# Transformer block: gated-recurrence and retention heads, output projection, convolutional gated FFN

A Trainium2 kernel in Tile, and a series of changes to it. Each change is traced through the code, then its result is given.

The kernel runs four HGRN heads and then four retention heads over four groups of 512 tokens, then the output projection and the FFN, with the projection and FFN products built from F16 pairs. For each head `step` runs a backward sweep over the groups in descending order, woven with the projections of the following step, while the previous head's forward sweep (`sweep2`) and its normalized, transposed store to `mixd` (`sweep2b`) run in ascending order. The partial outputs and queries of a group live in the single-buffered `ou{slot}` and `qf{slot}` tiles, whose slot numbering alternates between even and odd heads. Weight loads and modulation rows are queued in `todo` and issued by `tick`, which runs the computations of the previous tick's loads first. Tile derives the semaphores and the slot releases from the tile accesses, and `issue_after` adds a pure ordering edge.

## The inputs

The reference program's inputs, by name, type and shape:

~~~text
x: float32 [1, 2048, 1024]
c: float32 [1, 1024]
ctx: float32 [1, 256, 1024]
c_ctx: float32 [1024]
w_mod: float32 [1, 1024, 6144]
b_mod: float32 [1, 6144]
norm1_g: float32 [1, 1024]
w_in: float32 [1, 1024, 4608]
hgrn_lb: float32 [2, 2, 512]
hgrn_norm_g: float32 [1, 512]
ret_decay: float32 [1, 2, 4]
ret_norm_g: float32 [1, 512]
w_out: float32 [1, 1024, 1024]
norm2_g: float32 [1, 1024]
w_up: float32 [1, 1024, 5632]
conv_w: float32 [1, 3, 2816]
conv_b: float32 [1, 2816]
w_down: float32 [1, 2816, 1024]
final_g: float32 [1024]
~~~

## The kernel

This version passes the check below. Parts that the changes do not touch are left out, as marked.

~~~python
from contextlib import ExitStack
from itertools import chain
import numpy as np
import concourse.bass as bass
import concourse.tile as tile
from concourse import mybir
F32 = mybir.dt.float32
F16 = mybir.dt.float16
BF16 = mybir.dt.bfloat16
I32 = mybir.dt.int32
U8 = mybir.dt.uint8
AF = mybir.ActivationFunctionType
ALU = mybir.AluOpType
PSUM = bass.MemoryType.PSUM
P = 128
SEQ = 2048
D = 1024
KT = D // P
G = 512
NG = SEQ // G
CT = 256
NH = 4
FF = 2816
NF = FF // P
NJ = NF // 2
NIN = 4608
EPS = 1e-6
WR = 2
KL = 3
B = 32
LEVELS = (1, 2, 4, 8, 16, 32, 64)
V_N1, V_N2, V_LB, V_HN, V_RN, V_BM = 0, 8, 16, 32, 36, 40
NV = 88
KEPT = ("K0", "K1", "Q0", "Q1", "FG", "KTt", "ou0")
BANKS = dict(pj=3, sc=2, tu=3)
BUFS = dict(z=14, vg=7, q=4, wr=2, xs=3, Kl=KL, A=2, gate=NG + 1)
H = G // 2
RING = 10
SEQUENCE = 0, 1, 5, 6, 4, 3, 2
def view(t, off, dims):
    return bass.AP(t.tensor, t.offset + off, [t.ap[0]] + dims)
class Kern:
    def __init__(self, ctx, tc, I, out, dbg=None):
        self.ctx, self.tc, self.nc, self.I, self.out = ctx, tc, tc.nc, I, out
        self.dbg = dbg or {}
        self.mixp = {}
        self.nkq, self.todo, self.loaded = 0, [], []
    def dump(self, name, ap):
        if name in self.dbg:
            self.nc.sync.dma_start(self.dbg[name], ap)
    def rstd(self, pool, ssq, n, count):
        nc = self.nc
        v, y, t = (self.wp.tile([P, 4], F32, tag=f"rs_{a}", bufs=1 + (a == "y"), name="rs_" + a)[:, :n] for a in "vyt")
        nc.gpsimd.tensor_scalar(v, ssq, 1.0 / count, EPS, ALU.mult, ALU.add)
        nc.gpsimd.tensor_tensor(y, v, self.mhalf[:, :n], ALU.pow)
        nc.gpsimd.tensor_tensor(t, y, y, ALU.mult)
        nc.gpsimd.tensor_tensor(t, t, v, ALU.mult)
        nc.gpsimd.tensor_scalar(t, t, -0.5, 1.5, ALU.mult, ALU.add)
        nc.gpsimd.tensor_tensor(y, y, t, ALU.mult)
        return y
    def ps(self, tag, shape, name):
        return self.psum.tile(shape, F32, tag=tag, bufs=BANKS[tag], name=name)
    def mm3(self, ps, lhs, rhs, start, stop):
        mm = self.nc.tensor.matmul
        mm(ps, lhs(0), rhs(0), start=start, stop=False, skip_group_check=True)
        mm(ps, lhs(0), rhs(1), start=False, stop=False, skip_group_check=True)
        mm(ps, lhs(1), rhs(0), start=False, stop=stop, skip_group_check=True)
    def pow2(self, pool, src, n, name):
        nc = self.nc
        t = self.wp.tile([P, n], F32, tag="p2t", bufs=2, name="p2t")
        i = pool.tile([P, n], F32, tag=name + "i", bufs=1, name="p2i")
        s = pool.tile([P, n], F32, tag=name + "s", bufs=2, name="p2s")
# ... lines 73 to 85 left out
    def allmax(self, col, tag="tu"):
        row = self.ps(tag, [1, P], "row")
        self.nc.tensor.matmul(row, col, self.ident, start=True, stop=True, skip_group_check=True)
        m = self.wp.tile([1, 1], F32, tag="allmax", bufs=2, name="allmax")
# ... lines 90 to 93 left out
    def setup(self):
        nc, tc, ctx, I = self.nc, self.tc, self.ctx, self.I
        self.psum = ctx.enter_context(tc.tile_pool(name="psum", bufs=1, space=PSUM))
        self.cp = cp = ctx.enter_context(tc.tile_pool(name="const", bufs=1))
        self.wp = ctx.enter_context(tc.tile_pool(name="weights", bufs=1))
        self.kp = ctx.enter_context(tc.tile_pool(name="kept", bufs=1))
        dp = ctx.enter_context(tc.tile_pool(name="dram", bufs=1, space=bass.MemoryType.DRAM))
        self.mixd = [dp.tile([P, SEQ], F32, name=f"mixd{k}") for k in range(KT)]
        self.x1d = [dp.tile([P, D], F32, name=f"x1d{i}") for i in range(SEQ // P)]
        self.actd = [[dp.tile([P, NJ, 2, G], F16, name=f"actd{m}{t}") for t in range(2)] for m in range(7)]
        self.wdd = {m: dp.tile([P, NJ, G], F32, name=f"wdd{m}") for m in (3, 4, 5, 6)}
        self.mixctx = ExitStack()
        self.mp = self.mixctx.enter_context(tc.tile_pool(name="mix", bufs=1))
        self.ep = ep = self.mixctx.enter_context(tc.tile_pool(name="early", bufs=1, side="right"))
        self.hxd = [[dp.tile([P, 4, 2, H], F16, name=f"hxd{g}{m}") for m in range(7)] for g in range(NG)]
        self.hc = [ep.tile([P, 4, 2, P], F16, name=f"hc{m}") for m in range(7)]
        self.X = {}
        self.ident = cp.tile([P, P], F32, name="ident")
        self.masks = ep.tile([P, 5 * B], U8, name="masks")
        self.mhalf = cp.tile([P, 4], F32, name="mhalf")
        nc.gpsimd.memset(self.mhalf, -0.5)
        self.ones = cp.tile([P, 1], F32, name="ones")
        nc.gpsimd.memset(self.ones, 1.0)
        self.onesq = view(self.ones, 0, [[0, P]])
        self.dqx = cp.tile([P, 2], F32, name="dqx")
        self.xx = cp.tile([P, 1], F32, name="xx")
        self.sv = cp.tile([P, NV], F32, name="sv")
        self.cw = cp.tile([P, 4 * NF], F32, name="cw")
        self.modT = cp.tile([P, 2, 48], F32, name="modT")
        self.ssqB = cp.tile([P, NH, NG], F32, name="ssqB")
        self.lb = ep.tile([P, 2, NH], F32, name="lb")
        self.omlb = ep.tile([P, 2, NH], F32, name="omlb")
        self.silc = ep.tile([P, KT], F32, name="silc")
        self.silb = self.mp.tile([P, KT, B], F32, tag="Tb", bufs=1, name="silb")
        nc.vector.memset(self.silb, 0.0)
        self.sel = ep.tile([P, 2], F32, name="sel")
        mp = self.mp
        sc = mp.tile([2 * KT, P], F32, tag="Kl", bufs=KL, name="s_c")
# ... lines 132 to 137 left out
        s2 = mp.tile([NV, P], F32, tag="Kl", bufs=KL, name="s2")
# ... lines 139 to 145 left out
        s1 = mp.tile([4 * NF, P], F32, tag="Kl", bufs=KL, name="s1")
# ... lines 147 to 157 left out
    def small_vectors(self):
# ... lines 159 to 166 left out
        mf = self.mp.tile([P, 5 * B], F32, tag="Kl", bufs=KL, name="mf")
        nc.gpsimd.dma_start(mf, self.I["masks"])
        nc.vector.tensor_copy(self.masks, mf)
    def lower_bounds(self):
# ... lines 171 to 173 left out
        tmp = self.mp.tile([P, 24], F32, tag="Tb", bufs=1, name="tmp")
# ... lines 175 to 184 left out
    def mod_rows(self, rows, nr, j4):
        nc = self.nc
        if nr == 2:
            rs = self.mp.tile([P, 512], F32, tag="Kl", bufs=KL, name="modrow")
            nc.scalar.copy(rs, rows)
            rows = rs
        ps = self.ps("tu", [P, 4, 2], "modt_ps")
        for j in range(4):
            sel = self.sel if nr == 2 else self.ones
            nc.tensor.matmul(ps[:, j, :nr], rows[:, j * P:(j + 1) * P], sel, start=True, stop=True, skip_group_check=True)
        o = self.modT[:, :nr, 4 * j4:4 * j4 + 4].rearrange("p d j -> p j d")
        bm = view(self.sv, V_BM + 4 * j4, [[1, 4], [0, nr]])
        nc.vector.tensor_tensor(o, ps[:, :, :nr], bm, ALU.add)
# ... lines 198 to 223 left out
    def mod_later(self, j4):
        nc = self.nc
        wsrc = self.I["w_mod"][0].rearrange("(k p) n -> p k n", p=P)
        st = {}
        def item(k0):
            def load():
                st[k0] = w = [self.slot_tile([P, 512], F32, "q", "wm") for _ in range(2)]
                for kk in range(2):
                    nc.sync.dma_start(w[kk], wsrc[:, k0 + kk, 512 * j4:512 * j4 + 512])
            def comp():
                if k0 == 0:
                    st["acc"] = self.slot_tile([P, 512], F32, "FG", "macc")
                acc, w = st["acc"], st[k0]
                for kk in range(2):
                    c = self.silc[:, k0 + kk:k0 + kk + 1]
                    if k0 + kk == 0:
                        ins = nc.vector.tensor_scalar(acc, w[kk], c, None, ALU.mult)
                    else:
                        ins = nc.vector.scalar_tensor_tensor(acc, w[kk], c, acc, ALU.mult, ALU.add)
                if k0 + 2 == KT:
                    self.mod_rows(acc, 1, j4)
            return load, comp
        return [item(k0) for k0 in range(0, KT, 2)]
    def tick(self, n=2):
        for comp in self.loaded:
            comp()
        now, self.todo = self.todo[:n], self.todo[n:]
        for load, _ in now:
            if load:
                load()
        self.loaded = [c for _, c in now]
    def slot_tile(self, shape, dt, tag, name):
        if tag == "hx":
            return self.ep.tile(shape, dt, tag=tag, bufs=RING, name=name)
        pool = self.wp if tag in ("z", "vg", "q", "wr") else self.kp if tag in KEPT else self.fp if tag[0] in "xy" else self.mp
        return pool.tile(shape, dt, tag=tag, bufs=BUFS.get(tag, 1), name=name)
    def modulation(self, cpool, pool, gain, sc, sh, dqcol, room=1.0):
# ... lines 261 to 263 left out
        A = cpool.tile(shp, F32, name=f"A{dqcol}")
        B = cpool.tile(shp, F32, name=f"B{dqcol}")
        U = pool.tile(shp, F32, tag="ra", bufs=4, name="modu")
        nc.vector.tensor_scalar(U, sc, 1.0, None, ALU.add)
        nc.vector.tensor_tensor(U, U, gain, ALU.mult)
        j = pool.tile(shp, F32, tag="ra", bufs=4, name="modj")
        q = pool.tile([P, 2], F32, tag="wdq", bufs=4, name="modq")
# ... lines 271 to 274 left out
        if dqcol:
            sb = pool.tile([P, 1], F32, tag="edge", bufs=2, name="sumb")
# ... lines 277 to 293 left out
    def norm_rows(self, g, xn):
        nc = self.nc
        nt = len(xn)
        if g == NG - 1:
            self.junk = self.mp.tile([P, 512], F16, tag="qf3", bufs=1, name="junk")
        sq = self.mp.tile([P, 4, 2], F32, tag="sq8", bufs=2, name="sq8")
# ... lines 300 to 305 left out
        ssq = self.mp.tile([P, 4], F32, tag="ssq", bufs=2, name="ssq")
# ... lines 307 to 315 left out
    def transposed(self, xn, k, bank):
        tp = self.ps(bank, [P, G], "tp")
        for i, x in enumerate(xn):
            self.nc.tensor.transpose(tp[:, i * P:(i + 1) * P], x[k // 4][:, k % 4 * P:(k % 4 + 1) * P], self.ident)
        return tp[:, :len(xn) * P]
    def first_blocks(self, g, xn, places, bank, early=0):
# ... lines 322 to 324 left out
        X = self.hc if g is None else [None] * 7
        if g is not None:
            self.X[g] = X
        def pair(m, k, v, eng):
            if X[m] is None:
                X[m] = self.slot_tile([P, 4, 2, H], F16, "hx", "hx")
# ... lines 331 to 336 left out
        for k in range(4):
            for r in range(2):
# ... lines 339 to 342 left out
                A, B = (v[:, which, kk:kk + 1] for v in (A, B))
# ... lines 344 to 373 left out
        def piece(tag, size, i, st):
            if not st:
                st.append(self.slot_tile([P, size], F32, tag, name))
            return st[0][:, i * G // parts:(i + 1) * G // parts]
# ... lines 378 to 390 left out
    def features(self, h, g, ms=SEQUENCE):
        if g in self.X:
            return self.X.pop(g)
        X = [None] * 7
# ... lines 395 to 454 left out
        def kept(o, ps, f):
            if lin[f] is None:
                nc.scalar.copy(o, ps)
            else:
                nc.scalar.activation(o, ps, AF.Copy, scale=lin[f])
# ... lines 460 to 484 left out
    def whole(self, c, s):
        if s is None:
            return c
        self.last = self.nc.vector.tensor_tensor(s, c, s, ALU.add)
        return s
    def scaled(self, o, c, s, dq):
        if s is None:
            self.nc.scalar.activation(o, c, AF.Copy, scale=dq)
        else:
            self.nc.vector.scalar_tensor_tensor(o, c, dq, s, ALU.mult, ALU.add)
    def head_unit(self, mm, shape, evac, lin=(None, None), first=False):
        n = int(np.prod(shape[1:]))
        ct = self.mp.tile([P, 2, H], F32, tag="ct", bufs=2, name="ct")
        cb = self.mp.tile([P, H], F32, tag="cb", bufs=2, name="cb")
        temps = [ct[:, 0, :n], ct[:, 1, :n], cb[:, :n]]
        if len(shape) == 3:
            temps = [v.rearrange("p (c t) -> p c t", t=P) for v in temps]
        return self.unit(mm, shape, ("pj", "pj"), temps, evac, lin, first)
    def fm(self, W, X, n):
        def mm(ps, m, start, stop=True, w=None):
            w = W[m if w is None else w]
            for k in range(4):
                self.mm3(ps, lambda q: w[:, q, k], lambda q: X[m][:, k, q], start and k == 0, stop and k == 3)
        return mm, [P, n]
    def tm(self, W, X, n):
        def mm(ps, m, start, stop=True, w=None):
            w = W[m if w is None else w]
            for i in range(n // P):
                for k in range(4):
                    self.mm3(ps[:, i], lambda q: X[m][:, k, q, i * P:(i + 1) * P], lambda q: w[:, q, k],
                             start and i == 0 and k == 0, stop and i == n // P - 1 and k == 3)
        return mm, [P, n // P, P]
    def single(self, mm, shape, dq, out):
        nc = self.nc
        n = int(np.prod(shape[1:]))
        s = self.mp.tile([P, H], F32, tag="cb", bufs=2, name="cs")[:, :n]
        if len(shape) == 3:
            s = s.rearrange("p (c t) -> p c t", t=P)
        pa = self.ps("pj", shape, "pa")
        mm(pa, 0, True)
        nc.scalar.activation(s, pa, AF.Copy, scale=dq)
        yield
        pb = self.ps("pj", shape, "pb")
        mm(pb, 4, True, False, 0)
        yield
        mm(pb, 2, False, True, 1)
        nc.vector.scalar_tensor_tensor(out(1), pb, dq, s, ALU.mult, ALU.add)
        yield
        mm(pa, 1, False)
        nc.scalar.activation(out(0), pa, AF.Copy, scale=dq)
        yield
    def pair_blocks(self, raws, W, s, neg):
        nc = self.nc
        def emit(m, v):
            sc = neg if m == 3 else s
            nc.scalar.activation(W[m][:, 0], v, AF.Copy, scale=sc)
            nc.vector.scalar_tensor_tensor(W[m][:, 1], v, sc, W[m][:, 0], ALU.mult, ALU.subtract)
        blocks = [r[:, 4 * c:4 * c + 4] for r in raws for c in range(2)]
        yield from self.left_blocks(blocks, emit, nc.gpsimd.tensor_tensor)
    def scales(self, total, dqx, tag):
        nc, kp = self.nc, self.kp
        s, i = self.pow2(self.wp, total, 1, "w")
        neg = kp.tile([P, 1], F32, tag="neg", bufs=2, name="neg")
        nc.vector.tensor_scalar(neg, s, -1.0, None, ALU.mult)
        dq = kp.tile([P, 1], F32, tag=tag, bufs=2, name="dq")
# ... lines 550 to 554 left out
    def head_weights(self, h):
# ... lines 556 to 565 left out
        for nm, tag, cols in want:
            raws, st = [], {}
            def load(cols=cols, raws=raws, tag="ou2" if h == 0 and nm == "q" else "wr"):
                for c in cols:
                    raws.append(self.slot_tile([P, KT, P], F32, tag, "raw"))
                    nc.sync.dma_start(raws[-1], src[:, :, c:c + P])
            def start(nm=nm, tag=tag, raws=raws, st=st):
                n = len(raws)
                w = [self.slot_tile([P, 2, 4, P], F16, tag, "w_" + nm) for _ in range(7 if n == 2 else 2)]
                ssq = self.kp.tile([P, n], F32, tag=f"ssqw{n}", bufs=2, name="ssqw")
# ... lines 576 to 589 left out
            def more(st=st):
                next(st["steps"], None)
                next(st["steps"], None)
# ... lines 593 to 596 left out
    def kq_tiles(self):
        self.nkq = 1 - self.nkq
        return [self.slot_tile([P, 2, G], F32, f"{a}{self.nkq}", a) for a in "KQ"]
# ... lines 600 to 602 left out
        def evac(d, half, c, s):
            nc.scalar.activation(FG[:, d, half * n // 2:(half + 1) * n // 2], self.whole(c, s), AF.Sigmoid, scale=dq)
# ... lines 605 to 608 left out
    def totals(self, T, T2):
        tv = T.rearrange("p d (b two) -> p d b two", two=2)
        self.nc.vector.tensor_tensor(T2, tv[:, :, :, 0], tv[:, :, :, 1], ALU.mult)
        return T2
    def hg_context(self, pool, h, W, st):
        nc = self.nc
        n = CT
        FG = self.slot_tile([P, 2 * 2 * CT], F32, "KTt", "cFG")
        T = FG[:, :2 * n].rearrange("p (d t) -> p d t", d=2)
        yield from self.decay_gates(T, self.hc, h, n, W)
        KK = pool.tile([P, 2, n], F32, tag="A", bufs=2, name="cKK")
        nc.vector.tensor_scalar(KK, T, -1.0, 1.0, ALU.mult, ALU.add)
        w, dq = W["vg"]
        V = pool.tile([P, 2, P], F32, tag="Kl", bufs=KL, name="cV")
        yield from self.single(*self.tm(w, self.hc, P), dq, lambda half: V[:, half:half + 1])
        Tc = pool.tile([P, 2, 2], F32, tag="T128", bufs=2, name="cT128")
        o = 2 * n
        for lv in LEVELS:
# ... lines 627 to 631 left out
            T = self.totals(T, Tc if lv == 64 else FG[:, o:o + n // lv].rearrange("p (d t) -> p d t", d=2))
# ... lines 633 to 638 left out
        KTt = pool.tile([P, 2, 2, P], F32, tag="Kl", bufs=KL, name="cKT")
# ... lines 640 to 647 left out
    def context_states(self, pool, st, up, dec):
        nc = self.nc
        for d, order in ((0, (0, 1)), (1, (1, 0))):
            s0 = pool.tile([P, P], F32, tag=f"S{d}", bufs=3 - d, name="cs0")
            s1 = pool.tile([P, P], F32, tag=f"S{d}", bufs=3 - d, name="cs1")
# ... lines 653 to 655 left out
    def gate_tile(self):
        return self.mp.tile([P, G], F32, tag="gate", bufs=NG + 1, name="gate")
    def hg_proj(self, pool, h, g, W, pr, cur, first=False):
        nc = self.nc
        X = self.features(h, g)
        FG = self.slot_tile([P, 2, G], F32, "FG", "FG")
        yield from self.decay_gates(FG, X, h, G, W, first)
        qs = pool.tile([P, G], F32, tag="qs", bufs=1, name="qs")
        w, dq = W["q"]
        yield from self.single(*self.fm(w, X, H), dq, lambda half: qs[:, half * H:(half + 1) * H])
        K, Q = self.kq_tiles()
# ... lines 667 to 669 left out
        ks = pool.tile([P, G], F32, tag="Kl", bufs=KL, name="ks")
        nc.gpsimd.tensor_tensor(ks, K[:, 0], K[:, 1], ALU.add)
        V = pool.tile([P, 4, P], F32, tag="V", bufs=2, name="V")
# ... lines 673 to 682 left out
    def hg_sweep1(self, pool, h, g, slot, pr, st):
        nc = self.nc
        FG, K, Q, qs, ks, V, gate = (pr[n] for n in ("FG", "K", "Q", "qs", "ks", "V", "gate"))
        A = pool.tile([P, 4, P], F32, tag="A", bufs=2, name="A")
        Ad = pool.tile([P, 4, B], F32, tag="Ad", bufs=1, name="Ad")
# ... lines 688 to 693 left out
        T = FG
        T128 = pool.tile([P, 2, 4], F32, tag=f"T128_{slot}", bufs=1, name="T128")
        for li, lv in enumerate(LEVELS):
            nb = G // (2 * lv)
            near = 2 * lv <= B
            if near:
                Kl = pool.tile([P, G], F32, tag="Kl", bufs=KL, name="Kl")
# ... lines 701 to 715 left out
            T = self.totals(T, T128 if lv == 64 else
                            pool.tile([P, 2, nb], F32, tag="Ta" if lv in (1, 4, 16) else "Tb", bufs=1, name="T2"))
# ... lines 718 to 748 left out
        for i, c in enumerate((3, 2, 1, 0)):
            nc.tensor.matmul(op[:, c], A[:, c], V[:, c], start=(i == 0), stop=False, skip_group_check=True)
            nc.tensor.matmul(op[:, c], Q[:, 0, c * P:(c + 1) * P], Sb, start=False, stop=(i == 3), skip_group_check=True)
            S2 = KTt[:, 0, c] if c else pool.tile([P, P], F32, tag="S1", bufs=2, name="Sb")
# ... lines 753 to 759 left out
    def slot_tiles(self, slot):
        return (self.slot_tile([P, 2, G], F32, f"ou{slot}", "ou"),
                self.mp.tile([P, G], F32, tag=f"qf{slot}", bufs=1, name="qf"))
    def fwd_state(self, pool, st, r, tag):
        nc = self.nc
        o2 = self.ps("tu", [P, 4, P], "o2")
        Sf = st["Sf"]
        for c in range(4):
            nc.tensor.matmul(o2[:, c], r["qf"][:, c * P:(c + 1) * P], Sf, start=True, stop=True, skip_group_check=True)
            S2 = r["Uf"][:, c] if c < 3 else pool.tile([P, P], F32, tag="S0", bufs=3, name="Sf")
            nc.vector.scalar_tensor_tensor(S2, Sf, r["T128"][:, 0, c:c + 1], r["Uf"][:, c], ALU.mult, ALU.add)
            Sf = S2
        st["Sf"] = Sf
        return o2
    def head_out(self, pool, o, scr):
        nc = self.nc
        ssq = pool.tile([P, 4], F32, tag="ossq", bufs=2, name="ossq")
        for c in range(4):
            nc.scalar.activation(scr, o[:, c], AF.Square, accum_out=ssq[:, c:c + 1])
        return self.rstd(pool, ssq, 4, P)
    def head_transpose(self, o):
        nc = self.nc
        tp = self.ps("tu", [P, 4, P], "otp")
        for c in range(4):
            nc.tensor.transpose(tp[:, c], o[:, c], self.ident)
        return tp
    def hg_sweep2(self, pool, h, g, st):
# ... lines 787 to 792 left out
        r["rs"] = self.head_out(pool, o, r["qf"][:, :P])
    def hg_sweep2b(self, pool, h, g, st):
        nc = self.nc
        r = st["grp"][g]
        nc.vector.tensor_tensor(r["op"], r["op"], view(r["rs"], 0, [[1, 4], [0, P]]), ALU.mult)
        tp = self.head_transpose(r["op"])
        m = r["qf"] if h < NH - 1 else pool.tile([P, G], F32, tag="Kl", bufs=KL, name="m")
        nc.scalar.copy(m, tp.rearrange("p c t -> p (c t)"))
        nc.scalar.dma_start(self.mixd[h][:, g * G:(g + 1) * G], m)
    def weave(self, main, filler, n_main, n_fill):
        done = 0
        for j, _ in enumerate(main):
            while filler is not None and done * n_main < (j + 1) * n_fill:
                done += 1
                if next(filler, self) is self:
                    filler = None
        for _ in filler or ():
            pass
    def step(self, h, i, W, cur, prev, pr):
        pool = self.mp
        g = NG - 1 - i
        slot = i if h % 2 == 0 else NG - 1 - i
        hg, hgp = h < NH, h - 1 < NH
        if h < 2 * NH:
            main = (self.hg_sweep1 if hg else self.ret_sweep1)(pool, h % NH, g, slot, pr, cur)
        else:
            main = iter(())
        if prev is not None:
            (self.hg_sweep2 if hgp else self.ret_sweep2)(pool, (h - 1) % NH, i, prev)
        for j in range(3):
            next(main, None)
            yield
            if i == 0 and j == (1 if hg else 0) and h < 2 * NH:
                yield from (self.hg_context if hg else self.ret_context)(pool, h % NH, W, cur)
        if h or i:
            self.tick(self.n_tick)
        if prev is not None:
            (self.hg_sweep2b if hgp else self.ret_sweep2b)(pool, (h - 1) % NH, i, prev)
        yield from main
        if h or i:
            self.tick(self.n_tick)
    def heads(self):
        nc, pool = self.nc, self.mp
        W, items = self.W0, self.items0
        self.mod_first()
        items[5][0]()
        place = [self.gate_tile() for _ in range(4)]
        xc = self.load_rows(None, place)
        self.norm_rows(NG - 1, self.x3)
        for _, comp in items[:4]:
            comp()
        self.lower_bounds()
        self.mod1 = self.modulation(self.ep, pool, view(self.sv, V_N1, [[0, 2], [1, 8]]), self.modT[:, :, 8:16],
                                    self.modT[:, :, 0:8], 0, 1.3)
        ftags = "Kl", "Kl", "qf0", "qf1", "K0", "Q0"
        for _ in self.first_blocks(NG - 1, self.x3, self.places(ftags, "ftmp"), "pj", 1):
            pass
        for _, comp in items[4:]:
# ... lines 851 to 863 left out
        for s in range(4 * 2 * NH):
            h, i = divmod(s, NG)
            hn, inn = divmod(s + 1, NG)
            if i == 0:
                if h < 2 * NH - 1:
                    Wn, items = self.head_weights(h + 1)
                    n = -(-len(items) // 6)
                    if NH <= h < 2 * NH - 1:
                        mods = [it for c in ((4, 5, 6), (7, 8, 9), (10, 11))[h - NH] for it in self.mod_later(c)]
                        pairs = [items[k:k + 2] for k in range(0, len(items), 2)]
                        none = [(None, lambda: None)] * 2
                        items = []
                        while pairs or mods:
                            items += (pairs.pop(0) if pairs else none) + (mods[:2] or none)
                            mods = mods[2:]
                        n = 4
                    self.todo += items
                else:
                    items = self.out_weights()
                    self.todo += items[:5]
                    n = 1
                self.n_tick = n
            if i == NG - 1:
                while self.todo or self.loaded:
                    self.tick(4)
                if h == 2 * NH - 1:
                    self.todo += items[5:]
            blocks = None
            if s == 0:
# ... lines 893 to 916 left out
    def ret_consts(self):
# ... lines 918 to 920 left out
        tmp = self.mp.tile([P, 44], F32, tag="Tb", bufs=1, name="tmp")
# ... lines 922 to 936 left out
        self.Dm = cp.tile([P, NH, P], F32, name="Dm")
        self.qd = cp.tile([P, 2, NH], F32, name="qd")
        self.kd = cp.tile([P, 2, NH], F32, name="kd")
        self.cd = cp.tile([P, 2, NH], F32, name="cd")
        nc.scalar.activation(self.cd, lg.rearrange("p (d h) -> p d h", d=2), AF.Exp, scale=float(P))
        ramp = self.mp.tile([P, 4, P], F32, tag="Kl", bufs=KL, name="ramp")
# ... lines 943 to 945 left out
        e = self.mp.tile([P, 2, P], F32, tag="Kl", bufs=KL, name="re")
# ... lines 947 to 954 left out
    def ret_increments(self, h, kT, V, Kt):
        nc = self.nc
        n = Kt.shape[2]
        kp = self.ps("tu", [P, n, P], "rkp")
        for c in range(n):
            nc.tensor.transpose(kp[:, c], kT[:, c * P:(c + 1) * P], self.ident)
        for d in range(2):
            nc.scalar.activation(Kt[:, d], kp, AF.Copy, scale=self.kd[:, d, h:h + 1])
        yield
        ups = []
        for c0 in range(0, n, 2):
            up = self.ps("tu", [P, 2, 2, P], "rup")
            for c in range(2):
                for d in range(2):
                    nc.tensor.matmul(up[:, c, d], Kt[:, d, c0 + c], V[:, c0 + c], start=True, stop=True, skip_group_check=True)
            ups.append(up)
        yield
        return ups
    def ret_context(self, pool, h, W, st):
        nc = self.nc
        t = pool.tile([P, 2 * CT], F32, tag="qs", bufs=1, name="rckv")
# ... lines 976 to 980 left out
        (up,) = yield from self.ret_increments(h, kT, V, pool.tile([P, 2, 2, P], F32, tag="Kl", bufs=KL, name="rcK"))
        self.context_states(pool, st, lambda d, c: up[:, c, d], lambda d, c: self.cd[:, d, h:h + 1])
        yield
    def silu_bound(self, h, g, gate):
        junk = self.mp.tile([P, G], F16, tag="cb", bufs=2, name="junk")
        self.nc.scalar.activation(junk, gate.rearrange("p c t -> p (c t)"), AF.Square, accum_out=self.ssqB[:, h, g:g + 1])
    def ret_gate(self, h, g, W, cur):
        nc = self.nc
        w, dq = W["g"]
        X = self.features(NH + h, g, (0, 4, 2, 1))
        cur["sg"][g] = gate = self.gate_tile().rearrange("p (c t) -> p c t", t=P)
        yield from self.single(*self.tm(w, X, H), dq, lambda half: gate[:, 2 * half:2 * half + 2])
        nc.scalar.activation(gate, gate, AF.Silu)
        self.silu_bound(h, g, gate)
    def ret_proj(self, pool, h, g, W, pr, cur):
        nc = self.nc
        X = self.features(NH + h, g)
        qk, pt = self.kq_tiles()
        cos = pool.tile([P, G], F32, tag="Ta", bufs=1, name="cos")
        sin = pool.tile([P, G], F32, tag="Kl", bufs=KL, name="sin")
        for i, r in enumerate((cos, sin)):
            nc.scalar.dma_start(r, self.I["rope"][:, i, g * G:(g + 1) * G])
        w, dq = W["z"]
        if "dqk" not in W:
            W["dqk"] = self.kp.tile([P, 1], F32, tag="dqk", bufs=2, name="dqk")
            nc.vector.tensor_scalar(W["dqk"], dq, P ** -0.5, None, ALU.mult)
        def kq(f, half, c, s):
            self.scaled(qk[:, 1 - f, half * H:(half + 1) * H], c, s, dq if f else W["dqk"])
        yield from self.head_unit(*self.fm(w, X, H), kq, (W["dqk"], dq))
        for b in range(4):
            nc.scalar.dma_start(pt[32 * b:32 * b + 32], qk[32 * (b ^ 1):32 * (b ^ 1) + 32])
        V = pool.tile([P, 4, P], F32, tag="V", bufs=2, name="rV")
        if h < NH - 1:
# ... lines 1014 to 1023 left out
            self.silu_bound(h, g, gate)
            cur["sg"][g] = gate
        else:
            w, dqv = W["v"]
            yield from self.single(*self.tm(w, X, H), dqv, lambda half: V[:, 2 * half:2 * half + 2])
        nc.gpsimd.tensor_tensor(pt, pt, view(sin, 0, [[0, 2], [1, G]]), ALU.mult)
        with self.tc.issue_after(self.last.ins):
            nc.vector.tensor_tensor(qk, qk, view(cos, 0, [[0, 2], [1, G]]), ALU.mult)
        nc.vector.tensor_tensor(qk, qk, pt, ALU.add)
        pr.update(qk=qk, V=V)
    def ret_sweep1(self, pool, h, g, slot, pr, st):
        nc = self.nc
        qk, V = pr["qk"], pr["V"]
        sc = self.ps("sc", [P, 4, P], "rsc")
        for c in range(4):
            cs = slice(c * P, (c + 1) * P)
            nc.tensor.matmul(sc[:, c], qk[:, 1, cs], qk[:, 0, cs], start=True, stop=True, skip_group_check=True)
        A = pool.tile([P, 4, P], F32, tag="A", bufs=2, name="rA")
        nc.vector.tensor_tensor(A, sc, view(self.Dm, h * P, [[0, 4], [1, P]]), ALU.mult)
        yield
        Kt = self.slot_tile([P, 2, 4, P], F32, "KTt", "Kt")
        ups = yield from self.ret_increments(h, qk[:, 1], V, Kt)
        ou, qf = self.slot_tiles(slot)
        nc.scalar.copy(qf, qk[:, 0])
        Uf = ou[:, 1].rearrange("p (c t) -> p c t", t=P)
        for i in range(2):
            nc.scalar.copy(Uf[:, 2 * i:2 * i + 2], ups[i][:, :, 0])
        op = self.ps("sc", [P, 4, P], "rop")
        for c in range(4):
            nc.tensor.matmul(op[:, c], A[:, c], V[:, c], start=True, stop=True, skip_group_check=True)
        opart = ou[:, 0].rearrange("p (c t) -> p c t", t=P)
        nc.scalar.copy(opart, op)
        yield
        ob = self.ps("sc", [P, 4, P], "rob")
        Sb = st["Sb"]
        for c in (3, 2, 1, 0):
            nc.tensor.matmul(ob[:, c], qk[:, 0, c * P:(c + 1) * P], Sb, start=True, stop=True, skip_group_check=True)
            S2 = Kt[:, 0, c] if c else pool.tile([P, P], F32, tag="S1", bufs=2, name="rSb")
            nc.vector.scalar_tensor_tensor(S2, Sb, self.cd[:, 1, h:h + 1], ups[c // 2][:, c % 2, 1], ALU.mult, ALU.add)
            Sb = S2
            yield
        st["Sb"] = Sb
        nc.vector.scalar_tensor_tensor(opart, ob, self.qd[:, 1, h:h + 1], opart, ALU.mult, ALU.add)
        st["grp"][g] = dict(qf=qf, Uf=Uf, T128=view(self.cd, h, [[NH, 2], [0, 4]]), op=opart)
    def ret_sweep2(self, pool, h, g, st):
        nc = self.nc
# ... lines 1070 to 1073 left out
        r["rs"] = self.head_out(pool, o, r["qf"][:, :P])
    def ret_sweep2b(self, pool, h, g, st):
        nc = self.nc
        r = st["grp"][g]
        for c in range(4):
            nc.vector.scalar_tensor_tensor(r["op"][:, c], r["op"][:, c], r["rs"][:, c:c + 1], st["sg"][g][:, c], ALU.mult, ALU.mult)
        tp = self.head_transpose(r["op"])
        m = pool.tile([P, G], F32, tag="Kl", bufs=KL, name="m")
        nc.scalar.copy(m, tp.rearrange("p c t -> p (c t)"))
        nc.scalar.dma_start(self.mixd[4 + h][:, g * G:(g + 1) * G], m)
    def broadcast_cols(self, dtile, dst, j0):
        nc = self.nc
        for half in range(2):
            ps = self.ps("tu", [P, 4, P], "bc")
            for j in range(4):
                d = dtile(j)
                nc.vector.tensor_scalar(d, self.ident, self.modT[:, 0, j0 + 4 * half + j:j0 + 4 * half + j + 1], None, ALU.mult)
                nc.tensor.matmul(ps[:, j], view(self.ones, 0, [[0, P]]), d, start=True, stop=True, skip_group_check=True)
            nc.scalar.copy(dst[:, half * 512:half * 512 + 512], ps.rearrange("p j t -> p (j t)"))
    def out_weights(self):
        nc, I = self.nc, self.I
        self.so = self.cp.tile([P, 2, KT], F32, name="so")
        self.q8 = self.cp.tile([P, KT], F32, name="q8")
        self.wo = [None] * KT
        gain = lambda k: self.sv[:, V_HN + k:V_HN + k + 1]
        raws = {}
        def item(k):
            def load():
                raws[k] = self.wp.tile([P, D], F32, tag="wr", bufs=WR, name="wor")
                nc.sync.dma_start(raws[k], I["w_out"][0, k * P:(k + 1) * P])
            def comp():
                if k == 0:
                    self.g1b = self.slot_tile([P, D], F32, "FG", "g1b")
                    dg = self.mp.tile([P, 2, P], F32, tag="Tb", bufs=1, name="diag")
                    self.broadcast_cols(lambda j: dg[:, j % 2], self.g1b, 16)
                w = self.wo[k] = [self.slot_tile([P, 2, 512], F16, "q" if 2 * k + half < 4 else "z", "wo") for half in range(2)]
                raw = raws[k]
                nc.vector.tensor_tensor(raw, raw, self.g1b, ALU.mult)
                q = self.q8[:, k:k + 1]
                nc.scalar.activation(w[1].rearrange("p a n -> p (a n)"), raw, AF.Square, scale=gain(k), accum_out=q)
                s, i = self.pow2(self.wp, self.allsum(q), 1, "w")
                nc.vector.tensor_copy(self.so[:, 0, k:k + 1], s)
                nc.vector.tensor_copy(self.so[:, 1, k:k + 1], i)
                rk = self.wp.tile([P, 1], F32, tag="rk", bufs=2, name="rk")
                nc.vector.tensor_tensor(rk, s, gain(k), ALU.mult)
                for half in range(2):
                    v = raw[:, half * 512:half * 512 + 512]
                    nc.scalar.activation(w[half][:, 0], v, AF.Copy, scale=rk)
                    nc.vector.scalar_tensor_tensor(w[half][:, 1], v, rk, w[half][:, 0], ALU.mult, ALU.subtract)
            return load, comp
        return [item(k) for k in range(KT)]
    def mixed_pairs(self, g):
        nc, pool = self.nc, self.kp
        q = pool.tile([P, 1], F32, tag="edge", bufs=2, name="q1")
# ... lines 1128 to 1130 left out
        mm = pool.tile([P, 2], F32, tag="tap", bufs=2, name="mm")
# ... lines 1132 to 1134 left out
        smk = pool.tile([P, KT], F32, tag="ra", bufs=4, name="smk")
# ... lines 1136 to 1146 left out
        for k0 in range(0, KT, 2):
            f = self.wp.tile([P, 2, G], F32, tag="wr", bufs=WR, name="mxf")
# ... lines 1149 to 1161 left out
    def out_product(self, g):
# ... lines 1163 to 1165 left out
        for i in range(4):
            xi = x1[i]
            nc.sync.dma_start(xi, I["x"][0, (4 * g + i) * P:(4 * g + i + 1) * P])
            ts = slice(i * P, (i + 1) * P)
            ssq = self.kp.tile([P, 2], F32, tag="ssq", bufs=2, name="ssq2")
            for half in range(2):
                hs = slice(half * 512, half * 512 + 512)
                pp = self.ps("pj", [P, 512], "opp")
                for k in range(KT):
                    self.mm3(pp, lambda j: mp(k)[:, j, ts], lambda j: wo[k][half][:, j], k == 0, k == KT - 1)
                nc.vector.scalar_tensor_tensor(xi[:, hs], pp, io, xi[:, hs], ALU.mult, ALU.add)
                nc.scalar.activation(self.ps("tu", [P, 512], "junk"), xi[:, hs], AF.Square, accum_out=ssq[:, half:half + 1])
            nc.sync.dma_start(self.x1d[4 * g + i], xi)
            nc.gpsimd.tensor_tensor(ssq[:, 0:1], ssq[:, 0:1], ssq[:, 1:2], ALU.add)
            nc.vector.tensor_scalar(xi, xi, self.rstd(self.kp, ssq[:, 0:1], 1, D), None, ALU.mult)
        return [(x[:, :512], x[:, 512:]) for x in x1]
    def modulated(self, f, k, xn):
        A2, B2, _ = self.mod2
        self.nc.scalar.activation(f, self.transposed(xn, k, "sc"), AF.Identity, bias=B2[:, k:k + 1], scale=A2[:, k:k + 1])
    def feat_pair(self, x, v, eng):
        self.nc.scalar.copy(x[:, 0], v)
        eng.tensor_tensor(x[:, 1], v, x[:, 0], ALU.subtract)
    def second_norm_a(self, t, xa):
        place = (2, 4, 0, 3, 1, 5, 6) if t == 0 else (11, 12, 9, 8, 10, 7, 13)
        X = self.feats[t] = [None] * 7
# ... lines 1191 to 1199 left out
    def second_norm_b(self, t, xb):
        nc = self.nc
        X = self.feats[t]
# ... lines 1203 to 1245 left out
    def work(self, n):
        while n and self.bg:
            if next(self.bg[0], self) is self:
                self.bg.pop(0)
            else:
                n -= 1
    def ffn_setup(self):
        nc, cp = self.nc, self.cp
        self.onesb = cp.tile([P, 1], BF16, name="onesb")
# ... lines 1255 to 1270 left out
    def up_weights(self, j, ty):
# ... lines 1272 to 1279 left out
        W = [self.slot_tile([P, 2, 4, P], F16, "z", "w7") for _ in range(7)]
        ssq = kp.tile([P, 2], F32, tag="ssqw2", bufs=2, name="ssqw")
# ... lines 1282 to 1291 left out
        if ty == 0:
            tap = kp.tile([P, 2, 3], F32, tag="taps", bufs=2, name="taps")
            nc.vector.tensor_scalar(tap, view(self.cw, j, [[NJ, 2], [NF, 3]]), dq, None, ALU.mult)
            row = kp.tile([P, 2], F32, tag="row", bufs=2, name="row")
# ... lines 1296 to 1299 left out
        else:
            row = self.rows.pop(j)
            q = kp.tile([P, 2], F32, tag="wdq", bufs=4, name="q")
# ... lines 1303 to 1343 left out
    def gate_evac(self, j, t, act, ends):
# ... lines 1345 to 1347 left out
        def evac(f, half, c, s):
# ... lines 1349 to 1355 left out
            if not ends[f]:
                ends[f][4] = self.kp.tile([P, 4, 2], F32, tag=f"edge{f}", bufs=2, name="edge")
# ... lines 1358 to 1374 left out
        def evac(f, half, c, s):
            c = self.whole(c, s)
            a = act[t][f][:, half * G:half * G + G]
            self.nc.vector.scalar_tensor_tensor(a, c, dq, a, ALU.mult, ALU.mult)
        return evac
    def act_pairs(self, j, t, act):
        nc = self.nc
        s = self.sas[:, j:j + 1]
        def emit(m, v):
            p = self.slot_tile([P, 2, G], F16, "vg", "st")
            nc.scalar.activation(p[:, 0], v, AF.Copy, scale=s)
            nc.vector.scalar_tensor_tensor(p[:, 1], v, s, p[:, 0], ALU.mult, ALU.subtract)
            nc.sync.dma_start(self.actd[m][t][:, j], p)
        blocks = [act[f][:, c * G:c * G + G] for c in range(2) for f in range(2)]
        yield from self.left_blocks(blocks, emit, nc.gpsimd.tensor_tensor)
    def ahead(self, steps):
        next(steps)
        yield
    def ffn_up(self):
        U = self.up_weights(0, 1)
        self.bg.append(self.ahead(U))
        for j in range(NJ):
# ... lines 1397 to 1399 left out
            U = self.up_weights(j + 1, 0)
            for ty in range(2):
                if j + 1 < NJ and ty:
                    self.bg.append(U)
                    U = self.up_weights(j + 1, 1)
# ... lines 1405 to 1416 left out
    def down_weights(self, m, n):
# ... lines 1418 to 1420 left out
        W = [self.slot_tile([P, 4, 2, G], F16, tag, "wd") for tag in tags]
# ... lines 1422 to 1438 left out
    def act_load(self, m, t, n):
        src = self.actd[m][t]
        X = []
# ... lines 1442 to 1447 left out
    def ffn_down(self):
        nc, I, kp = self.nc, self.I, self.kp
        q = kp.tile([P, 1], F32, tag="neg", bufs=2, name="qd")
# ... lines 1451 to 1454 left out
        ndn = kp.tile([P, 1], F32, tag="neg", bufs=2, name="ndn")
# ... lines 1456 to 1464 left out
        C = {}
# ... lines 1466 to 1488 left out
        def finish(a, t, i, half, pd=None):
            if pd is None:
                c, x, row = residual(a, t, i, half)
            else:
# ... lines 1493 to 1496 left out
            if half:
                ssqs[a, t, i] = fs[:, len(ssqs)]
            ssq = ssqs[a, t, i]
            nc.scalar.activation(x, c, AF.Square, accum_out=ssq[:, half:half + 1])
            if not half:
                nc.gpsimd.tensor_tensor(ssq[:, 0:1], ssq[:, 0:1], ssq[:, 1:2], ALU.add)
                r = self.rstd(kp, ssq[:, 0:1], 1, D)
                for half in (1, 0):
                    c, hs = C[a, t, i, half], slice(half * G, half * G + G)
                    stt(c, c, r, fgb[:, hs], ALU.mult, ALU.mult)
                    nc.sync.dma_start(self.out[0, row:row + P, hs], c)
        loads = [(n, m, t) for n, m in enumerate(order) for t in range(2)]
        nxt = self.act_load(order[0], 0, 0)
        for s, (n, m, t) in enumerate(loads):
            x = nxt
            if s + 1 < len(loads):
                nxt = self.act_load(loads[s + 1][1], loads[s + 1][2], s + 1)
            if t == 0 and n + 1 < len(order):
                self.bg.append(self.down_weights(order[n + 1], n + 1))
            if m in (0, 5):
                place("A", t, int(m == 5))
# ... lines 1518 to 1520 left out
            for i in range(4):
# ... lines 1522 to 1524 left out
                A = lambda half: C["A", t, i, half]
                B = lambda half: C["B", t, i, half]
# ... lines 1527 to 1555 left out
    def run(self):
# ... lines 1557 to 1560 left out
        self.fp = ctx.enter_context(tc.tile_pool(name="feats", bufs=1, side="right"))
# ... lines 1562 to 1564 left out
def _consts():
    s = np.arange(P)
    masks = []
    for h in LEVELS:
        same = (s[:, None] // (2 * h)) == (s[None, :] // (2 * h))
        m = (same & ((s[:, None] // h) != (s[None, :] // h))).astype(np.float32)
        if 2 * h <= B:
            masks.append(np.concatenate([m[j:j + B, j:j + B] for j in range(0, P, B)], 0))
    masks = np.concatenate(masks, 1)
    f = s.astype(np.float32)
    ramp = np.zeros((P, 4, P), np.float32)
    rel = f[None, :] - f[:, None]
    ramp[:, 0], ramp[:, 1] = np.maximum(rel, 0), np.maximum(-rel, 0)
    ramp[:, 2], ramp[:, 3] = rel >= 0, rel <= 0
    colr = np.stack([P - 1 - f, f, f + 1, P - f], 1).astype(np.float32)
    fr = (np.float32(10000.0) ** (-np.arange(32, dtype=np.float32) / np.float32(32))).astype(np.float32)
    pos = np.arange(64, dtype=np.float32)
    ang = (fr[s % 32][:, None] * pos[None, :]).astype(np.float32)
    sign = np.where((s % 64) < 32, -1.0, 1.0).astype(np.float32)
    tok = np.arange(SEQ)
    at = np.where((s < 64)[:, None], ang[:, tok // 64], ang[:, tok % 64])
    rope = np.stack([np.cos(at), np.sin(at) * sign[:, None]], 1).astype(np.float32)
    return dict(ident=np.eye(P, dtype=np.float32), masks=masks, ramp=ramp, colr=colr, rope=rope)
_INS = ['x', 'c', 'ctx', 'c_ctx', 'w_mod', 'b_mod', 'norm1_g', 'w_in', 'hgrn_lb', 'hgrn_norm_g', 'ret_decay',
        'ret_norm_g', 'w_out', 'norm2_g', 'w_up', 'conv_w', 'conv_b', 'w_down', 'final_g']
def kernel(**inputs):
# ... lines 1591 to 1593 left out
    arrays, I = {}, {}
    named = {k: np.ascontiguousarray(inputs[k]) for k in _INS}
    named.update(_consts())
    for name, a in named.items():
        arrays[f"in_{name}_dram"] = a
        I[name] = nc.dram_tensor(f"in_{name}_dram", a.shape, mybir.dt.from_np(a.dtype), kind="ExternalInput").ap()
    out = nc.dram_tensor("out_0_dram", (1, SEQ, D), F32, kind="ExternalOutput").ap()
    with tile.TileContext(nc, schedule_with_timeline_sim=True) as tc, ExitStack() as ctx:
        Kern(ctx, tc, I, out).run()
    r = _run(nc, [arrays], core_ids=[0])
    return r.results[0]["out_0_dram"]
~~~

## The check

Each version is built for the chip and then run in the instruction-level simulator with its race detector on. The run must end, and the outputs must be finite and agree with the reference within bounds. A version can fail by a data race (a PSUM bank conflict among them), a semaphore race, a deadlock, NaN or inf, wrong values, a read of memory that it has not written, or a refusal by the build. The simulator fills memory that was never written with NaN and refuses most reads of bytes that still belong to an earlier tile. Tile gives a tile its slot at its first write; tiles of one tag take their slots in the order in which the code first writes them, while other ready work may be reordered; a deadlock over slots is found when the kernel is built.

## Change 1, to the kernel above

~~~diff
--- before.py
+++ after.py
@@ -37,6 +37,7 @@
 H = G // 2
 RING = 10
 SEQUENCE = 0, 1, 5, 6, 4, 3, 2
+HALVES = np.arange(P).reshape(2, 2, 32).transpose(1, 0, 2).reshape(P)
 def view(t, off, dims):
     return bass.AP(t.tensor, t.offset + off, [t.ap[0]] + dims)
 class Kern:
@@ -234,12 +235,13 @@
                 if k0 == 0:
                     st["acc"] = self.slot_tile([P, 512], F32, "FG", "macc")
                 acc, w = st["acc"], st[k0]
-                for kk in range(2):
-                    c = self.silc[:, k0 + kk:k0 + kk + 1]
-                    if k0 + kk == 0:
-                        ins = nc.vector.tensor_scalar(acc, w[kk], c, None, ALU.mult)
-                    else:
-                        ins = nc.vector.scalar_tensor_tensor(acc, w[kk], c, acc, ALU.mult, ALU.add)
+                with self.tc.issue_after(self.mark.ins):
+                    for kk in range(2):
+                        c = self.silc[:, k0 + kk:k0 + kk + 1]
+                        if k0 + kk == 0:
+                            nc.vector.tensor_scalar(acc, w[kk], c, None, ALU.mult)
+                        else:
+                            nc.vector.scalar_tensor_tensor(acc, w[kk], c, acc, ALU.mult, ALU.add)
                 if k0 + 2 == KT:
                     self.mod_rows(acc, 1, j4)
             return load, comp
@@ -1007,8 +1009,9 @@
         def kq(f, half, c, s):
             self.scaled(qk[:, 1 - f, half * H:(half + 1) * H], c, s, dq if f else W["dqk"])
         yield from self.head_unit(*self.fm(w, X, H), kq, (W["dqk"], dq))
-        for b in range(4):
-            nc.scalar.dma_start(pt[32 * b:32 * b + 32], qk[32 * (b ^ 1):32 * (b ^ 1) + 32])
+        sines = view(sin, 0, [[0, 2], [1, G]])
+        nc.gpsimd.tensor_tensor(pt[64:], qk[:64], sines[:64], ALU.mult)
+        nc.vector.tensor_tensor(pt[:64], qk[64:], sines[64:], ALU.mult)
         V = pool.tile([P, 4, P], F32, tag="V", bufs=2, name="rV")
         if h < NH - 1:
             w, dqv = W["vg"]
@@ -1026,7 +1029,6 @@
         else:
             w, dqv = W["v"]
             yield from self.single(*self.tm(w, X, H), dqv, lambda half: V[:, 2 * half:2 * half + 2])
-        nc.gpsimd.tensor_tensor(pt, pt, view(sin, 0, [[0, 2], [1, G]]), ALU.mult)
         with self.tc.issue_after(self.last.ins):
             nc.vector.tensor_tensor(qk, qk, view(cos, 0, [[0, 2], [1, G]]), ALU.mult)
         nc.vector.tensor_tensor(qk, qk, pt, ALU.add)
@@ -1039,7 +1041,7 @@
             cs = slice(c * P, (c + 1) * P)
             nc.tensor.matmul(sc[:, c], qk[:, 1, cs], qk[:, 0, cs], start=True, stop=True, skip_group_check=True)
         A = pool.tile([P, 4, P], F32, tag="A", bufs=2, name="rA")
-        nc.vector.tensor_tensor(A, sc, view(self.Dm, h * P, [[0, 4], [1, P]]), ALU.mult)
+        self.mark = nc.vector.tensor_tensor(A, sc, view(self.Dm, h * P, [[0, 4], [1, P]]), ALU.mult)
         yield
         Kt = self.slot_tile([P, 2, 4, P], F32, "KTt", "Kt")
         ups = yield from self.ret_increments(h, qk[:, 1], V, Kt)
@@ -1059,7 +1061,7 @@
         for c in (3, 2, 1, 0):
             nc.tensor.matmul(ob[:, c], qk[:, 0, c * P:(c + 1) * P], Sb, start=True, stop=True, skip_group_check=True)
             S2 = Kt[:, 0, c] if c else pool.tile([P, P], F32, tag="S1", bufs=2, name="rSb")
-            nc.vector.scalar_tensor_tensor(S2, Sb, self.cd[:, 1, h:h + 1], ups[c // 2][:, c % 2, 1], ALU.mult, ALU.add)
+            self.mark = nc.vector.scalar_tensor_tensor(S2, Sb, self.cd[:, 1, h:h + 1], ups[c // 2][:, c % 2, 1], ALU.mult, ALU.add)
             Sb = S2
             yield
         st["Sb"] = Sb
@@ -1580,9 +1582,9 @@
     fr = (np.float32(10000.0) ** (-np.arange(32, dtype=np.float32) / np.float32(32))).astype(np.float32)
     pos = np.arange(64, dtype=np.float32)
     ang = (fr[s % 32][:, None] * pos[None, :]).astype(np.float32)
-    sign = np.where((s % 64) < 32, -1.0, 1.0).astype(np.float32)
+    sign = np.where(s < 64, 1.0, -1.0).astype(np.float32)
     tok = np.arange(SEQ)
-    at = np.where((s < 64)[:, None], ang[:, tok // 64], ang[:, tok % 64])
+    at = np.where((HALVES < 64)[:, None], ang[HALVES][:, tok // 64], ang[HALVES][:, tok % 64])
     rope = np.stack([np.cos(at), np.sin(at) * sign[:, None]], 1).astype(np.float32)
     return dict(ident=np.eye(P, dtype=np.float32), masks=masks, ramp=ramp, colr=colr, rope=rope)
 _INS = ['x', 'c', 'ctx', 'c_ctx', 'w_mod', 'b_mod', 'norm1_g', 'w_in', 'hgrn_lb', 'hgrn_norm_g', 'ret_decay',
@@ -1594,6 +1596,10 @@
     arrays, I = {}, {}
     named = {k: np.ascontiguousarray(inputs[k]) for k in _INS}
     named.update(_consts())
+    order = np.arange(NIN)
+    for o in range(2560, 3584, P):
+        order[o:o + P] = o + HALVES
+    named["w_in"] = np.ascontiguousarray(named["w_in"][:, :, order])
     for name, a in named.items():
         arrays[f"in_{name}_dram"] = a
         I[name] = nc.dram_tensor(f"in_{name}_dram", a.shape, mybir.dt.from_np(a.dtype), kind="ExternalInput").ap()
~~~

The change replaces the four partition-block copies into pt by two multiplications across partition halves, permutes w_in columns and rope rows to suit, and issues the mod_later accumulations after self.mark. Two things are to be checked: whether the w_in order, the rope rows and the signs describe one rotation under HALVES, and whether self.mark always names an earlier vector instruction that does not depend on those accumulations.

`HALVES` puts source row 64a + 32b + c at position 64b + 32a + c. Rotation partners differ only in b, so they now lie 64 rows apart. `order` permutes eight blocks of 128 columns, as many as q and k of four heads, and sums over channels in `rsc` and the states ignore a shared order. Rows p and p + 64 have equal a and c, hence equal angles in `at`. Destination b = 1 needs +sin: `pt[64:]` takes `qk[:64]` with sign 1. Destination b = 0 needs −sin: `pt[:64]` takes `qk[64:]` with sign −1. Each product's inputs start at one partition, 0 or 64, and both read `qk` before the in-place cos product is traced.

The last step of head 3 empties `todo` and `loaded`, so the first tick of head 4 computes nothing. Three `next(main, None)` have already passed the product into `A`, which sets `self.mark`. Marked instructions touch `A`, `sc`, `Dm`, `Sb`, `S2`, `cd` and `ups`, never `acc` or `w`, and are traced earlier, so every added edge points backward.

Verdict: it passes the check.

Result: the version passed the check.

## Change 2, on top of change 1

~~~diff
--- before.py
+++ after.py
@@ -1009,9 +1009,8 @@
         def kq(f, half, c, s):
             self.scaled(qk[:, 1 - f, half * H:(half + 1) * H], c, s, dq if f else W["dqk"])
         yield from self.head_unit(*self.fm(w, X, H), kq, (W["dqk"], dq))
-        sines = view(sin, 0, [[0, 2], [1, G]])
-        nc.gpsimd.tensor_tensor(pt[64:], qk[:64], sines[:64], ALU.mult)
-        nc.vector.tensor_tensor(pt[:64], qk[64:], sines[64:], ALU.mult)
+        for b in range(4):
+            nc.scalar.dma_start(pt[32 * b:32 * b + 32], qk[32 * (b ^ 1):32 * (b ^ 1) + 32])
         V = pool.tile([P, 4, P], F32, tag="V", bufs=2, name="rV")
         if h < NH - 1:
             w, dqv = W["vg"]
@@ -1029,8 +1028,8 @@
         else:
             w, dqv = W["v"]
             yield from self.single(*self.tm(w, X, H), dqv, lambda half: V[:, 2 * half:2 * half + 2])
-        with self.tc.issue_after(self.last.ins):
-            nc.vector.tensor_tensor(qk, qk, view(cos, 0, [[0, 2], [1, G]]), ALU.mult)
+        for t, r, eng in ((qk, cos, nc.vector), (pt, sin, nc.gpsimd)):
+            eng.tensor_tensor(t, t, view(r, 0, [[0, 2], [1, G]]), ALU.mult)
         nc.vector.tensor_tensor(qk, qk, pt, ALU.add)
         pr.update(qk=qk, V=V)
     def ret_sweep1(self, pool, h, g, slot, pr, st):
@@ -1041,7 +1040,7 @@
             cs = slice(c * P, (c + 1) * P)
             nc.tensor.matmul(sc[:, c], qk[:, 1, cs], qk[:, 0, cs], start=True, stop=True, skip_group_check=True)
         A = pool.tile([P, 4, P], F32, tag="A", bufs=2, name="rA")
-        self.mark = nc.vector.tensor_tensor(A, sc, view(self.Dm, h * P, [[0, 4], [1, P]]), ALU.mult)
+        nc.vector.tensor_tensor(A, sc, view(self.Dm, h * P, [[0, 4], [1, P]]), ALU.mult)
         yield
         Kt = self.slot_tile([P, 2, 4, P], F32, "KTt", "Kt")
         ups = yield from self.ret_increments(h, qk[:, 1], V, Kt)
~~~

The change brings back the four block copies from qk to pt and the plain cos and sin multiplications, and sets self.mark only in the last loop of ret_sweep1. Two things are to be checked: whether self.mark is set before the first mod_later computation reads it, and whether the b ^ 1 block exchange pairs the rows that the HALVES order of w_in and rope makes partners.

The last step of head 3 empties `todo` and `loaded`. In head 4, step 0, three `next(main, None)` stop at the second yield of `ret_increments`, before any assignment to `self.mark`, but the first tick only loads, because `loaded` is empty. `yield from main` then runs the loop over `c` with its four assignments, and only the second tick calls a `mod_later` computation. The mark exists in time.

Under `HALVES` the four 32-row positions hold source blocks 0, 2, 1, 3. Partners are source blocks 0 and 1, and 2 and 3, which lie two positions apart. `qk[32 * (b ^ 1):32 * (b ^ 1) + 32]` exchanges neighbouring positions, so source block 0 meets block 2 and block 1 meets block 3.

Row 0 should become x0·cos − x32·sin. It gets x64 in place of x32. A second fault follows: `sin` now multiplies the destination row, while `np.where(s < 64, 1.0, -1.0)` holds the sign for the source row, so the term is added. This is no rotation, and `qk` feeds every retention score and the increments of the states in `ret_sweep1`, so the output is wrong.

Verdict: it gives wrong values.

Result: the version gave wrong values.

~~~text
output 0 (1, 2048, 1024): relative error 8.162e-01 (under 2e-2 is asked for); farthest at (0, 1229, 256): -20.6567440032959 for 10.54056453704834
~~~

## Change 3, to the kernel above

~~~diff
--- before.py
+++ after.py
@@ -870,13 +870,8 @@
                     n = -(-len(items) // 6)
                     if NH <= h < 2 * NH - 1:
                         mods = [it for c in ((4, 5, 6), (7, 8, 9), (10, 11))[h - NH] for it in self.mod_later(c)]
-                        pairs = [items[k:k + 2] for k in range(0, len(items), 2)]
-                        none = [(None, lambda: None)] * 2
-                        items = []
-                        while pairs or mods:
-                            items += (pairs.pop(0) if pairs else none) + (mods[:2] or none)
-                            mods = mods[2:]
-                        n = 4
+                        items = items[:4] + mods + items[4:]
+                        n = 3
                     self.todo += items
                 else:
                     items = self.out_weights()
@@ -999,7 +994,7 @@
         cos = pool.tile([P, G], F32, tag="Ta", bufs=1, name="cos")
         sin = pool.tile([P, G], F32, tag="Kl", bufs=KL, name="sin")
         for i, r in enumerate((cos, sin)):
-            nc.scalar.dma_start(r, self.I["rope"][:, i, g * G:(g + 1) * G])
+            nc.sync.dma_start(r, self.I["rope"][:, i, g * G:(g + 1) * G])
         w, dq = W["z"]
         if "dqk" not in W:
             W["dqk"] = self.kp.tile([P, 1], F32, tag="dqk", bufs=2, name="dqk")
@@ -1026,9 +1021,8 @@
         else:
             w, dqv = W["v"]
             yield from self.single(*self.tm(w, X, H), dqv, lambda half: V[:, 2 * half:2 * half + 2])
-        nc.gpsimd.tensor_tensor(pt, pt, view(sin, 0, [[0, 2], [1, G]]), ALU.mult)
-        with self.tc.issue_after(self.last.ins):
-            nc.vector.tensor_tensor(qk, qk, view(cos, 0, [[0, 2], [1, G]]), ALU.mult)
+        for t, r, eng in ((qk, cos, nc.vector), (pt, sin, nc.gpsimd)):
+            eng.tensor_tensor(t, t, view(r, 0, [[0, 2], [1, G]]), ALU.mult)
         nc.vector.tensor_tensor(qk, qk, pt, ALU.add)
         pr.update(qk=qk, V=V)
     def ret_sweep1(self, pool, h, g, slot, pr, st):
~~~

The change queues all mod_later items after the first four weight items with three per tick, loads cos and sin from sync, and drops issue_after around the qk multiplication. Two things are to be checked: whether one tick's wm loads can obtain "q" slots without blocking cos and sin on sync, and whether pt's copies read qk before it is multiplied in place.

Each `mod_later` load takes two "q" tiles, so three loads in one tick want six, and "q" has four buffers. The later tiles wait until an earlier item's computation, traced in the next tick, has read its pair. That computation reads `w`, `silc` and `acc`. `acc` takes the single "FG" buffer once its earlier tile, head 3's `FG` or the preceding `acc`, has had its last reader. None of these instructions reads `cos`, `sin` or `qk`. The loads of `cos` ("Ta") and `sin` ("Kl") belong to other tags, so while a `wm` load has no slot they are ready work that Tile may place ahead of it on sync. The waits form a line, from load to computation to release, and no circle. The emptying loop at `i == NG - 1` still finishes the next head's weights before that head's first projection.

The four copies into `pt` are traced before the loop over `qk` and `pt`. The in-place product writes `qk` and so waits for those reads, and the `pt` product waits for the four writes. `issue_after` carried only order, no data. The final addition follows both products.

Verdict: it passes the check.

Result: the version passed the check.

## Change 4, to the kernel above

~~~diff
--- before.py
+++ after.py
@@ -813,21 +813,27 @@
         g = NG - 1 - i
         slot = i if h % 2 == 0 else NG - 1 - i
         hg, hgp = h < NH, h - 1 < NH
-        if h < 2 * NH:
+        last = h == 2 * NH
+        sweep2, sweep2b = (self.hg_sweep2, self.hg_sweep2b) if hgp else (self.ret_sweep2, self.ret_sweep2b)
+        other = lambda sweep, k: sweep(pool, (h - 1) % NH, k, prev)
+        if not last:
             main = (self.hg_sweep1 if hg else self.ret_sweep1)(pool, h % NH, g, slot, pr, cur)
         else:
             main = iter(())
-        if prev is not None:
-            (self.hg_sweep2 if hgp else self.ret_sweep2)(pool, (h - 1) % NH, i, prev)
+        if prev is not None and (last or i == 0):
+            other(sweep2, i)
         for j in range(3):
             next(main, None)
             yield
-            if i == 0 and j == (1 if hg else 0) and h < 2 * NH:
+            if i == 0 and j == (1 if hg else 0) and not last:
                 yield from (self.hg_context if hg else self.ret_context)(pool, h % NH, W, cur)
         if h or i:
             self.tick(self.n_tick)
-        if prev is not None:
-            (self.hg_sweep2b if hgp else self.ret_sweep2b)(pool, (h - 1) % NH, i, prev)
+        if prev is not None and (last or i == 0):
+            other(sweep2b, i)
+        ahead = prev is not None and not last and i + 1 < NG
+        if ahead:
+            other(sweep2, i + 1)
         yield from main
         if h or i:
             self.tick(self.n_tick)
~~~

The change runs the previous head's sweep2 for group i + 1 inside step i, and calls sweep2b when i is 0 or the step belongs to the last round. Two things are to be checked: whether prev's Sf still passes through the groups in ascending order, and whether sweep2b runs for each group so that all columns of mixd are written.

Step 0 calls `other(sweep2, 0)` and then, under `ahead`, `other(sweep2, 1)`. Steps 1 and 2 call it for groups 2 and 3, and step 3 has `i + 1 < NG` false. `fwd_state` therefore reads and replaces `st["Sf"]` for groups 0, 1, 2, 3 in order. The last round calls `sweep2` for each `i`. The state order holds.

The store to `mixd` is in `sweep2b`. Its only remaining call stands under `prev is not None and (last or i == 0)`. For heads 0 to 6 that is true in step 0 alone, so groups 1, 2 and 3 have a `sweep2` and no `sweep2b`. Only head 7, finished in the last round, gets all four. `mixd[0]` thus receives columns 0 to 511 of its 2048.

`mixd` is a DRAM tile that nothing else fills, so the simulator leaves NaN in the other 1536 columns. `mixed_pairs` starts at `k0` 0 and takes a group of 512 columns per head. For group 1 the whole block of `mixd[0]` is NaN. Whatever the memory held there, it would not be the heads' output.

Verdict: it produces NaN or inf.

Result: the version produced NaN or inf.

~~~text
NonfiniteError: mixd0_69 has 65536 nan elements, 100%
~~~

## Change 5, to the kernel above

~~~diff
--- before.py
+++ after.py
@@ -813,24 +813,32 @@
         g = NG - 1 - i
         slot = i if h % 2 == 0 else NG - 1 - i
         hg, hgp = h < NH, h - 1 < NH
-        if h < 2 * NH:
+        last = h == 2 * NH
+        sweep2, sweep2b = (self.hg_sweep2, self.hg_sweep2b) if hgp else (self.ret_sweep2, self.ret_sweep2b)
+        other = lambda sweep, k: sweep(pool, (h - 1) % NH, k, prev)
+        if not last:
             main = (self.hg_sweep1 if hg else self.ret_sweep1)(pool, h % NH, g, slot, pr, cur)
         else:
             main = iter(())
-        if prev is not None:
-            (self.hg_sweep2 if hgp else self.ret_sweep2)(pool, (h - 1) % NH, i, prev)
+        if prev is not None and (last or i == 0):
+            other(sweep2, i)
         for j in range(3):
             next(main, None)
             yield
-            if i == 0 and j == (1 if hg else 0) and h < 2 * NH:
+            if i == 0 and j == (1 if hg else 0) and not last:
                 yield from (self.hg_context if hg else self.ret_context)(pool, h % NH, W, cur)
         if h or i:
             self.tick(self.n_tick)
-        if prev is not None:
-            (self.hg_sweep2b if hgp else self.ret_sweep2b)(pool, (h - 1) % NH, i, prev)
+        if prev is not None and (last or i == 0):
+            other(sweep2b, i)
+        ahead = prev is not None and not last and i + 1 < NG
+        if ahead:
+            other(sweep2, i + 1)
         yield from main
         if h or i:
             self.tick(self.n_tick)
+        if ahead:
+            other(sweep2b, i + 1)
     def heads(self):
         nc, pool = self.nc, self.mp
         W, items = self.W0, self.items0
~~~

The change runs the previous head's sweep2 for group i + 1 before the rest of main in step i, and its sweep2b after the second tick. Two things are to be checked: whether o2 can obtain a "tu" bank while main still holds its own "tu" tiles, and whether r["rs"] keeps its slot and value until sweep2b of that group reads it.

"tu" has three banks. In `ret_sweep1` three `next(main, None)` end after `ups` is built: two "tu" tiles stay held until their last readers in the rest of main, and `kp` is freed once the scalar engine has scaled it into `Kt`. One bank remains. In step 0 `tp` of `sweep2b` takes it and frees it after the copy into `m`; then `o2` takes it. `o2` is written from `r["qf"]` and `Sf` and freed by the vector update of `r["op"]`, none of which needs the rest of main. Under `hg_sweep1` the call stands where the kernel above already traced a "tu" tile, `tp`, ahead of the rest of main.

`r["rs"]` is a "rs_y" tile, with two buffers. Between `other(sweep2, i + 1)` and `other(sweep2b, i + 1)` run the rest of main, the projections woven with it and one tick, and none of their printed lines calls `rstd`. Tile also keeps the slot until its last reader, the product in `sweep2b`, which is traced in the same step. Step i + 1 then fills the `ou` and `qf` slot of that group after the last uses of those tiles, and each group is stored once.

Verdict: it passes the check.

Result: the version passed the check.
